# A change to a kernel

A Trainium2 kernel in Tile. Each change is traced through the code before it is run; then its result is given, and at the end why.

## The inputs

From the reference program:

~~~python
D_MODEL = 1024
BATCH = 1
SEQ = 512
DEPTH = 4
DEC_BATCH = 1
DEC_SEQ = 64
PAST_LEN = 512
CHUNK = 64
N_MIXERS = 3
N_HEADS = 16
N_KV_HEADS = 4
HEAD_DIM = 64
GQA_GROUP = N_HEADS // N_KV_HEADS
WINDOW = 128
WIN_CHUNKS = WINDOW // CHUNK
NUM_BUCKETS = 32
MAX_DISTANCE = 128
CONV_WIDTH = 31
MIX_BLOCK = 128
CMLP_GROUPS = 4
CMLP_DIM = 2 * D_MODEL
D_FF = 2816
FFN_CONV_WIDTH = 3
N_ATTN_LAYERS = (DEPTH + 2) // 3
N_CONV_LAYERS = (DEPTH + 1) // 3
N_CMLP_LAYERS = DEPTH // 3
RMS_EPS = 1e-6
LN_EPS = 1e-5
kernel_name = 'hybrid_chunk_causal_streaming_encoder_step'
~~~

The reference program's inputs, by name, type and shape:

~~~text
x_prompt: float32 [1, 512, 1024]
x_sample: float32 [1, 64, 1024]
cache_attn_k: float32 [2, 1, 128, 4, 64]
cache_attn_v: float32 [2, 1, 128, 4, 64]
state_conv: float32 [1, 1, 30, 1024]
state_ffn_conv: float32 [4, 1, 2, 5632]
rel_bias_table: float32 [32, 16]
norm_gain: float32 [4, 4, 1024]
attn_w_qkv: float32 [2, 1024, 1536]
attn_b_qkv: float32 [2, 1536]
attn_w_o: float32 [2, 1024, 1024]
attn_b_o: float32 [2, 1024]
attn_sinks: float32 [2, 16]
conv_w_pw1: float32 [1, 1024, 2048]
conv_b_pw1: float32 [1, 2048]
conv_w_dw: float32 [1, 31, 1024]
conv_b_dw: float32 [1, 1024]
conv_ln_g: float32 [1, 1024]
conv_ln_b: float32 [1, 1024]
conv_w_pw2: float32 [1, 1024, 1024]
conv_b_pw2: float32 [1, 1024]
cmlp_w_in: float32 [1, 1024, 4096]
cmlp_b_in: float32 [1, 4096]
cmlp_ln_g: float32 [1, 2048]
cmlp_ln_b: float32 [1, 2048]
cmlp_w_s: float32 [1, 4, 128, 128]
cmlp_b_s: float32 [1, 4, 128]
cmlp_w_out: float32 [1, 2048, 1024]
cmlp_b_out: float32 [1, 1024]
ffn_w_up: float32 [4, 1024, 5632]
ffn_w_dw: float32 [4, 3, 5632]
ffn_b_dw: float32 [4, 5632]
ffn_w_down: float32 [4, 2816, 1024]
~~~

## The kernel

This version passes the check below. Parts that the changes do not touch are left out, as marked.

~~~python
from contextlib import ExitStack
import concourse.bass as bass
import concourse.tile as tile
from concourse import mybir
from concourse.masks import make_identity
from concourse._compat import with_exitstack
F32 = mybir.dt.float32
F32R = mybir.dt.float32r
I32 = mybir.dt.int32
AF = mybir.ActivationFunctionType
ALU = mybir.AluOpType
AX = mybir.AxisListType
PSUM = bass.MemoryType.PSUM
DRAM = bass.MemoryType.DRAM
P = 128
D = 1024
KD = 8
NT = 576
HALF = ((0, 256), (256, 320))
FF = 2816
NF = 22
# ... lines 22 to 108 left out
FLAG = 2
# ... lines 110 to 131 left out
):
    nc = tc.nc
    V, S, G, T = nc.vector, nc.scalar, nc.gpsimd, nc.tensor
# ... lines 135 to 140 left out
    up = pool("ub", 4)
# ... lines 142 to 157 left out
    def u_tile(name, shape, dt=F32):
        return up.tile(shape, dt, tag="ub", name=name)
    def w_tile(name, shape, dt=F32):
        return wp.tile(shape, dt, tag="t", name=name)
# ... lines 162 to 166 left out
    G.tensor_tensor(ident4, ident[:, :32], ident[:, 32:64], ALU.add)
    for q in (64, 96):
        G.tensor_tensor(ident4, ident4, ident[:, q : q + 32], ALU.add)
# ... lines 170 to 173 left out
    def columns(name, pieces, n, tile_pool=None, tag="ct", bufs=2):
        pt = ms_tile(f"{name}_ps")
        ct = (tile_pool or sp).tile([P, n], F32, tag=tag, bufs=bufs, name=name)
        at, group, used, stage = 0, [], 0, None
# ... lines 178 to 188 left out
        for a in starts:
            stage = w_tile(f"{name}_r{a}", [P, P])
# ... lines 191 to 195 left out
                        to = to.rearrange("r (a b) -> r a b", a=src.shape[1])
                    nc.sync.dma_start(to, src[done : done + take])
                    m = max(m, used_ + take)
            T.transpose(pt[:, a : a + m], stage[:m], ident[:m, :m])
        S.copy(ct, pt[:, :n])
        return ct
    def gain(i, s, t):
        c = (i * 4 + s) * 8 + t
        return gains[0][:, c : c + 1]
    def weights(name, load, shape, eng=V):
        n = 1
        for s in shape:
            n *= s
        st = stp.tile([P, 1024], F32, tag="st", name=f"{name}_f")
        names = " ".join("abc"[: len(shape)])
        sizes = dict(zip("abc", shape))
        view = (lambda t: t[:, :n].rearrange(f"p ({names}) -> p {names}", **sizes))
        load(view(st))
        hi = whp.tile([P, 1024], F32R, tag="wh", name=f"{name}_h")
        lo = wlp.tile([P, 1024], F32R, tag="wl", name=f"{name}_l")
        for a in range(0, n, WCUT):
            e = min(n, a + WCUT)
            S.copy(hi[:, a:e], st[:, a:e])
            def low(eng=eng or V, a=a, e=e):
                eng.tensor_tensor(lo[:, a:e], st[:, a:e], hi[:, a:e].bitcast(F32), ALU.subtract)
            if eng:
                low()
            else:
                pending.append(low)
        return view(hi), view(lo)
    pending = []
    def lo_eng(n):
        return V if n >= POOLW else None
    def rows_cols(w, k0, nk, c0, ncol):
        return w[k0 * P : (k0 + nk) * P, c0 : c0 + ncol].rearrange("(k p) c -> p k c", p=P)
    def wload(name, w, k0, nk, c0, ncol, eng=V):
        def load(st):
            nc.sync.dma_start(st, rows_cols(w, k0, nk, c0, ncol))
        return weights(name, load, [nk, ncol], eng)
    def mm3(ps, items, start=0, stop=None):
        n = len(items)
        for i in range(start, n if stop is None else stop):
            (lh, ll), (rh, rl) = items[i]
# ... lines 239 to 244 stand in the diff
            if not made:
                made.append(mm_tile(name)[:m, :n])
            return made[0]
        return get
    class Product:
        def __init__(self, bank, items, w=0):
            self.bank, self.items, self.w = bank, items, w
        def all(self):
            mm3(self.bank(), self.items)
        def early(self, k):
            l, r = self.items[k]
            T.matmul(self.bank(), l[0], r[0], start=(k == 0), stop=False)
            T.matmul(self.bank(), l[self.w], r[1 - self.w], start=False, stop=False)
        def late(self):
            for k, (l, r) in enumerate(self.items):
                T.matmul(self.bank(), l[1 - self.w], r[self.w], start=False, stop=(k == len(self.items) - 1))
        def step(self, k):
            mm3(self.bank(), self.items, k, k + 1)
    def finish(parts):
        for part in parts:
            if part:
# ... lines 266 to 271 stand in the diff
        v, b = narrow("v"), narrow("b", I32)
        y = b.bitcast(F32)
        t, u, z, w, o, s1, s2 = (narrow(tag) for tag in ("t", "u", "z", "w", "o", "s1", "s2"))
        return o, [
            lambda: V.tensor_scalar(v, ps, scale, eps, ALU.mult, ALU.add),
            lambda: V.tensor_scalar(b, v.bitcast(I32), -0.5, 1597463007.0, ALU.mult, ALU.add),
            lambda: V.tensor_tensor(t, y, y, ALU.mult),
            lambda: V.scalar_tensor_tensor(u, t, -0.5 * 0.375, v, ALU.mult, ALU.mult),
            lambda: V.scalar_tensor_tensor(z, u, 1.5 * 0.375, y, ALU.add, ALU.mult),
            lambda: V.tensor_tensor(s1, z, z, ALU.mult),
            lambda: V.scalar_tensor_tensor(s2, s1, 1.0 / 0.375**2, v, ALU.mult, ALU.mult),
            lambda: V.scalar_tensor_tensor(w, s2, 10.0 / 3.0, s2, ALU.subtract, ALU.mult),
            lambda: V.scalar_tensor_tensor(o, w, 5.0, z, ALU.add, ALU.mult),
        ]
    def rsqrt(*args):
        o, steps = rsqrt_steps(*args)
        for step in steps:
            step()
        return o
    class RowSums:
        def __init__(self, name, hf, ps=None):
            self.ps, self.hf, self.first = ms_tile(f"{name}_c") if ps is None else ps, hf, True
        def add(self, parts, last, weight=None):
            columns = [(0, P, 0, 0), (0, P, 1, P)] + [(0, 64, 2, 256), (64, 64, 2, 192)] * self.hf
            ops = [(t, c) for t in parts for c in columns]
            for q, (t, (o, m, j, a)) in enumerate(ops):
                T.matmul(self.ps[o : o + m, j : j + 1], t[:, a : a + m], (ones if weight is None else weight)[:, :1], start=self.first, stop=(last and q >= len(ops) - 1 - self.hf))
                self.first = False
        def all(self, parts):
            self.add(parts, True)
            return self.ps[:, : 2 + self.hf]
    def spread(name, r, hf, ps=None, upper=False):
        ps = ms_tile(f"{name}_b") if ps is None else ps
        for j in range(2):
            T.matmul(ps[:, j * P : (j + 1) * P], r[:, j : j + 1].to_broadcast([P, P]), ident, start=True, stop=True)
        if hf == 1:
            a = 64 * upper
            T.matmul(ps[:, 256:320], r[a : a + 64, 2:3].to_broadcast([64, P]), ident[a : a + 64, a : a + 64], start=True, stop=True)
        return ps[:, : HALF[hf][1]]
    def half(t, hf):
        a, n = HALF[hf]
        return t[:, a : a + n]
    class Squares:
        def __init__(self, name, acc, hf, apart, new=w_tile):
            self.name, self.acc, self.hf, self.apart, self.new = name, half(acc, hf), hf, apart, new
            self.n, self.parts, self.rows = 0, [self.acc], None
        def add(self, src, eng=None):
# ... lines 319 to 325 left out
            else:
                q = self.new(f"{self.name}_sq{self.n}", [P, 320])[:, : HALF[self.hf][1]]
                square(q)
                if self.n < KD - self.apart:
                    G.tensor_tensor(self.acc, self.acc, q, ALU.add)
                else:
                    self.parts.append(q)
            self.n += 1
        def begin(self):
            self.rows = RowSums(self.name, self.hf)
            self.rows.add(self.parts[:-1], False)
            self.parts = self.parts[-1:]
        def sums(self):
            self.rows = self.rows or RowSums(self.name, self.hf)
            return self.rows.all(self.parts)
# ... lines 341 to 343 left out
    class BankSums:
        def __init__(self, name, acc, hf, new, tag=ms_tile):
            self.name, self.acc, self.hf, self.new, self.tag = name, half(acc, hf), hf, new, tag
            self.n, self.parts, self.ps = 0, [], None
        def add(self, src):
            q = self.new(f"{self.name}_sq{self.n + len(self.parts)}", [P, 320])[:, : HALF[self.hf][1]]
            S.activation(q, src, AF.Square)
            self.parts.append(q)
        def flush(self):
            if self.ps is None:
                self.ps = self.tag(f"{self.name}_c")
            for q in self.parts:
                g = 32 * (self.n % 4)
                T.matmul(self.ps[g : g + 32, : HALF[self.hf][1]], ones[:, :32], q, start=(self.n < 4), stop=(self.n >= 4))
                self.n += 1
            self.parts = []
        def copy(self):
            S.copy(self.acc, self.ps[:, : HALF[self.hf][1]])
        def sums(self):
            rows = RowSums(self.name, self.hf, self.ps)
            rows.add([self.acc], True, thirty2)
            return self.ps[:, : 2 + self.hf]
    x = [xp.tile([P, NT], F32, tag=f"x{t}", name=f"x{t}") for t in range(KD)]
    class Norm:
        def __init__(self, i, s):
# ... lines 369 to 374 left out
            self.R = cp.tile([P, NT], F32, tag="R", name=f"{n}_R")
# ... lines 376 to 380 left out
        def square(self, t, hf, eng=None):
            if self.sq[hf] is None:
                if (self.i, self.s) == (layers[0], 0):
                    self.sq[hf] = Squares(f"{self.name}_{hf}", self.acc, hf, 0)
                else:
                    self.sq[hf] = BankSums(f"{self.name}_{hf}", self.acc, hf, w_tile, ms_tile if hf else mm_tile)
            self.sq[hf].add(half(x[t], hf), *(eng,) * (eng is not None))
# ... lines 388 to 391 left out
        def spread(self, hf):
            S.copy(half(self.R, hf), spread(f"{self.name}_{hf}", self.r[hf], hf, self.sq[hf].ps))
# ... lines 394 to 397 left out
        def pair(self, k, hf):
            return half(self.hi[k], hf), half(self.lo[k], hf)
        def products(self, w, hf):
            return [((w[0][:, k], w[1][:, k]), self.pair(k, hf)) for k in range(KD)]
        def tokens(self, k, a, n):
            return self.hi[k][:, a : a + n], self.lo[k][:, a : a + n]
    class Output:
# ... lines 405 to 412 left out
        def psum(self, m, hf):
            return mm_tile(f"{self.name}_p{m}_{hf}")[:, : HALF[hf][1]]
        def evacuate(self, m, hf, ps, first, last, square=True):
            ys = half(self.y[m], hf)
            if not first:
                V.tensor_tensor(ys, ps, ys, ALU.add)
            elif self.bias is not None:
                S.activation(ys, ps, AF.Identity, bias=self.bias[:, m : m + 1])
            else:
                S.copy(ys, ps)
            if last and square:
                self.sq[hf].add(ys)
                if self.final:
                    S.activation(ys, ys, AF.Copy, scale=gain(self.i, self.s, m))
# ... lines 427 to 429 left out
        def block(self, name, wchunk, per, kt, first, last, tail=4, m0=0):
            for m0 in range(m0, KD, per):
                wh, wl = wchunk(m0)
                nk = wh.shape[1]
                def items(m, hf):
                    c = (m - m0) * P
                    return [((wh[:, k, c : c + P], wl[:, k, c : c + P]), kt(k, hf)) for k in range(nk)]
                for hf in range(2):
                    for m in range(m0, m0 + per):
                        if hf and last and m0 >= KD - tail:
                            self.left.append((m, items(m, hf)))
                            continue
                        ps = self.psum(m, hf)
                        mm3(ps, items(m, hf))
                        self.evacuate(m, hf, ps, first, last)
            self.first = first
        def late(self):
            def run(m, items):
                ps = self.psum(m, 1)
                mm3(ps, items)
                return lambda **kw: self.evacuate(m, 1, ps, self.first, True, **kw)
            return [lambda u=u: run(*u) for u in self.left]
    CONV_ENGINES = {mybir.EngineType.Activation, mybir.EngineType.DVE, mybir.EngineType.Pool, mybir.EngineType.PE}
# ... lines 453 to 455 left out
    ENGINES = {mybir.EngineType.DVE, mybir.EngineType.PE}
    def between(out, n, begun):
# ... lines 458 to 460 left out
        lows, parts, chains, rb = {}, [[], []], {}, {}
        at = {}
        def part(hf, j):
            made = parts[hf]
            while sum(len(p[0]) for p in made) <= j:
                made.append(next(begun[len(made)]))
# ... lines 467 to 470 left out
        def load(i):
            n0 = len(pending)
            next(begun[i // 2])
            lows[i] = pending[n0:]
            del pending[n0:]
        def do(kind, t):
# ... lines 477 to 482 left out
            elif kind == "Q":
                out.sq[1].add(half(out.y[out.left[t][0]], 1))
            elif kind == "G":
                out.sq[1].flush()
            elif kind == "F":
                out.sq[1].copy()
# ... lines 489 to 503 left out
            elif kind in "Xx":
                V.scalar_tensor_tensor(xs, ys, gain(out.i, out.s, t), xs, ALU.mult, ALU.add)
# ... lines 506 to 513 left out
            elif kind in "ao":
                n.sq["ao".index(kind)].copy()
# ... lines 516 to 518 left out
            elif kind in "qM":
                hf = "qM".index(kind)
                S.copy(half(n.R, hf), rb[n, hf])
            elif kind == "P":
                part(0, t).early(times("P", t))
            elif kind == "Z":
                part(0, t).late()
            elif kind == "U":
                part(1, t).step(times("U", t))
            else:
                parts["ef".index(kind)][t][1]()
        with tc.manual_schedule(engines={*ENGINES, mybir.EngineType.Activation}):
# ... lines 531 to 535 left out
    def after(out):
        xo = {}
        def turned(name, src, b, c):
            n = 128 if b < 4 else 64
            pt = mm_tile(name)
            for t in range(4):
                T.transpose(pt[:n, t * P : (t + 1) * P], src[c * 4 + t][:, b * P : b * P + n], ident)
            return pt[:n]
        def turn(b, c):
            xo[b, c] = b_tile(f"xo{b}_{c}", [P, 512])[: 128 if b < 4 else 64]
            S.copy(xo[b, c], turned(f"xo{b}_{c}_p", x, b, c))
        def store(b, c, pt):
# ... lines 548 to 551 left out
            if b == 4:
                q = b_tile(f"yo{b}_{c}", [P, 512])[:n]
                S.activation(q, pt, AF.Copy, scale=r)
                G.tensor_tensor(o, q, o, ALU.add)
            else:
                V.scalar_tensor_tensor(o, pt, r, o, ALU.mult, ALU.add)
            nc.sync.dma_start(dst[:, c * 512 : (c + 1) * 512], o)
        for b in range(5):
            for c in range(2):
                turn(b, c)
        pts = {}
        for u, products in enumerate(out.late()):
            evacuate = products()
            if u == 0:
                chain = out.scale_steps(0)
            evacuate()
# ... lines 568 to 587 left out
            n = 128 if b < 4 else 64
            src = x_prompt[0, b * P : (b + 1) * P] if b < 4 else x_sample[0]
            for c in range(2):
                pieces[b, c] = b_tile(f"xin{b}{c}", [P, 512])
        def start(blocks):
            for b in blocks:
                n = 128 if b < 4 else 64
                src = x_prompt[0, b * P : (b + 1) * P] if b < 4 else x_sample[0]
                for c in range(2):
                    nc.sync.dma_start(pieces[b, c][:n], src[:, c * 512 : (c + 1) * 512])
        return pieces, start
    def turn_x(pieces, blocks):
        for b in blocks:
            n = 128 if b < 4 else 64
            for c in range(2):
                pt = mm_tile(f"xt{b}_{c}")
                for t in range(4):
                    T.transpose(pt[:, t * P : t * P + n], pieces[b, c][:n, t * P : (t + 1) * P], ident[:n, :n])
                for t in range(4):
                    (V.tensor_copy if t % 2 else S.copy)(x[c * 4 + t][:, b * P : b * P + n], pt[:, t * P : t * P + n])
    FBLK = ((0, 2), (2, 4), (6, 4), (10, 4), (14, 4), (18, 4))
    def ffn(i):
        wd = ffn_w_dw[i].rearrange("w (c p) -> (w c) p", p=P)
        bd = ffn_b_dw[i].rearrange("(c p) -> c p", p=P)
        st = state_ffn_conv[i, 0].rearrange("w (c p) -> (w c) p", p=P)
        ct = columns(f"f{i}_ct", [(wd, 132), (bd, 44), (st, 88)], 264).rearrange("p (s c) -> p s c", c=44)
        fo = sp.tile([P, 2, 2, 44], F32, tag="fo", bufs=1, name=f"f{i}_fo")
        yield
        a_hi, a_lo = {}, {}
        w_up, w_down = ffn_w_up[i], ffn_w_down[i]
        def pair(p):
            n = f"f{i}_{p}"
            ws = []
            for q in range(2):
                ws.append(wload(f"{n}_w{q}", w_up, 0, KD, q * FF + p * P, P, lo_eng(p)))
                yield
            ub = []
            def begin():
                for q in range(2):
                    c = q * NF + p
                    ub.append(up.tile([P, 580], F32, tag="ub", name=f"{n}_ub{q}"))
                    G.memset(ub[q][:, 0:2], 0.0)
# ... lines 630 to 644 stand in the diff
                G.tensor_copy(fo[:, 0, :, c], ub[q][:, 512:514])
                G.tensor_copy(fo[:, 1, :, c], ub[q][:, 578:580])
                y = w_tile(f"{n}_c{q}", [P, 578])
                S.activation(y, ub[q][:, 2:580], AF.Identity, bias=ct[:, 3, c : c + 1], scale=ct[:, 2, c : c + 1])
                V.scalar_tensor_tensor(y, ub[q][:, 1:579], ct[:, 1, c : c + 1], y, ALU.mult, ALU.add)
                V.scalar_tensor_tensor(y, ub[q][:, 0:578], ct[:, 0, c : c + 1], y, ALU.mult, ALU.add)
                cv[q] = y
            S.activation(cv[0], cv[0], AF.Gelu_apprx_tanh)
            am = w_tile(f"{n}_a", [P, NT])
            V.tensor_tensor(am[:, 0:512], cv[0][:, 0:512], cv[1][:, 0:512], ALU.mult)
            V.tensor_tensor(am[:, 512:576], cv[0][:, 514:578], cv[1][:, 514:578], ALU.mult)
            a_hi[p] = b_tile(f"{n}_ah", [P, NT], F32R)
            a_lo[p] = b_tile(f"{n}_al", [P, NT], F32R)
            S.copy(a_hi[p], am)
            V.tensor_tensor(a_lo[p], am, a_hi[p].bitcast(F32), ALU.subtract)
        def block(b):
            k0, nk = FBLK[b]
            last = b == len(FBLK) - 1
            def wchunk(m0):
                return wload(f"f{i}_d{b}_{m0}", w_down, k0, nk, m0 * P, 256)
            def kt(k, hf):
                return half(a_hi[k0 + k], hf), half(a_lo[k0 + k], hf)
            out.block(f"f{i}_b{b}", wchunk, 2, kt, b == 0, last, tail=FTAIL)
        h = Norm(i, 2)
        begun = [pair(p) for p in range(2)]
        yield h, begun
# ... lines 671 to 677 stand in the diff
        while b < len(FBLK):
            if b == len(FBLK) - 1:
                yield
            block(b)
            b += 1
        yield out
        for s, dst in ((0, p_ffn_conv), (1, s_ffn_conv)):
            pt = ms_tile(f"f{i}_fo{s}")
            T.transpose(pt[:88, :P], fo[:, s].rearrange("p t c -> p (t c)"), ident)
            rows = sp.tile([88, P], F32, tag="forow", bufs=1, name=f"f{i}_fr{s}")
            S.copy(rows, pt[:88, :P])
            nc.sync.dma_start(dst[i, 0].rearrange("w (c p) -> (w c) p", p=P), rows)
    rel = []
    def relative_bias():
        if rel:
            return rel[0]
        table = cp.tile([32, 16], F32, tag="table", name="table")
        nc.sync.dma_start(table, rel_bias_table)
        oh = b_tile("onehot_sb", [32, LT])
        nc.sync.dma_start(oh, onehot)
        pb = ms_tile("bias_ps")
        T.matmul(pb[:16, :LT], table, oh, start=True, stop=True)
        bsb = b_tile("bias_sb", [16, LT])
        S.mul(bsb, pb[:16, :LT], 8.0)
        bias_1 = dp.tile([16, LT], F32, tag="bias1", name="bias_1")
        nc.sync.dma_start(bias_1, bsb)
        bias_r = dp.tile([P, 16 * LT], F32, tag="biasr", name="bias_r")
        nc.sync.dma_start(bias_r, bass.AP(bias_1.tensor, bias_1.offset, [[0, P], [1, 16 * LT]]))
        rel.append(bias_r)
        return bias_r
    def attention(i, j, late=False):
        n = f"t{i}"
        w_qkv, b_qkv, w_o = attn_w_qkv[j], attn_b_qkv[j], attn_w_o[j]
        qb = [dram(b_qkv, p * 512, [[64, 4], [256, 2], [1, 64]]) for p in range(2)]
        kb = b_qkv[1024:1280].rearrange("(c p) -> c p", p=P)
        ob = attn_b_o[j].rearrange("(c p) -> c p", p=P)
        ct = sp.tile([P, 18], F32, tag="ct", name=f"{n}_ct")
        vb = sp.tile([P, 256], F32, tag="mix", name=f"{n}_vb")
        sink = sp.tile([P, 2, 16], F32, tag="sink", name=f"{n}_sink")
        nsink = sp.tile([P, 2, 16], F32, tag="nsink", name=f"{n}_nsink")
        vt = [b_tile(f"{n}_v{c}", [P, 2, 256]) for c in range(3)]
        ks = b_tile(f"{n}_ks", [P, 2, 192])
        def constants():
            rows = w_tile(f"{n}_rows", [18, P])
            for p in range(2):
                nc.sync.dma_start(rows[p * 4 : p * 4 + 4].rearrange("g (s d) -> g s d", s=2), qb[p])
# ... lines 724 to 726 left out
            T.transpose(pt[:, :18], rows, ident[:18, :18])
            S.copy(ct, pt[:, :18])
# ... lines 729 to 741 left out
            for p in range(2):
                T.transpose(ptc[:, p * P : (p + 1) * P], ck[:, p * P : (p + 1) * P], ident)
            S.copy(ks[:, :, 0:128], ptc[:, :256].rearrange("p (a b) -> p a b", a=2))
        if not late:
            constants()
        yield constants
        def project(name, w, hf, bias, prompt, sample):
            ps = bank(name, n=HALF[hf][1])
            def evacuate():
                for dst, a, e in ((prompt, 0, 256), (sample, 256, 320))[: 1 + hf]:
                    V.tensor_tensor(dst, ps()[:, a:e], h.R[:, hf * 256 + a : hf * 256 + e], ALU.mult)
                    S.activation(dst, dst, AF.Identity, bias=bias)
            return Product(ps, h.products(w, hf)), evacuate
# ... lines 755 to 758 left out
        def value(b):
            m = 128 if b < 4 else 64
            ps = bank(f"{n}_vp{b}", m, 256)
            def evacuate():
                r = h.r[b // 2] if b < 4 else h.r[1]
                c = b % 2 if b < 4 else 2
                V.scalar_tensor_tensor(vtok(b), ps(), r[:m, c : c + 1], vb[:m], ALU.mult, ALU.add)
            return Product(ps, [(h.tokens(k, b * P, m), (wv[k // 4][0][:, k % 4], wv[k // 4][1][:, k % 4])) for k in range(KD)], 1), evacuate
        def together(parts):
            products, evacuations = zip(*parts)
            return products, lambda: [e() for e in evacuations]
        wk, wv = [], []
        def keys():
            for p in range(2):
                wk.append(wload(f"{n}_wk{p}", w_qkv, 0, KD, 1024 + p * P, P, V if late else lo_eng(0)))
                yield
            for hf in range(2):
                yield together([key(p, hf) for p in range(2)])
        def values():
            for c in range(2):
                wv.append(wload(f"{n}_wv{c}", w_qkv, 4 * c, 4, 1280, 256, V if late else lo_eng(1)))
                yield
            yield together([value(b) for b in range(2)])
            yield together([value(b) for b in range(2, 5)])
        h = Norm(i, 0)
        begun = [keys(), values()]
        yield h, begun
        finish(begun[0])
        ko = w_tile(f"{n}_ko", [P, 2, 256])
        pk = ms_tile(f"{n}_kop")
        for p in range(2):
            T.transpose(pk[:, p * P : (p + 1) * P], kt[p][:, 384:512], ident)
            T.transpose(pk[:64, 256 + p * P : 256 + (p + 1) * P], ks[:, p, 128:192], ident)
        S.copy(ko[:, 0], pk[:, :256])
        S.copy(ko[:64, 1], pk[:64, 256:512])
# ... lines 794 to 796 left out
        finish(begun[1])
# ... lines 798 to 800 left out
        ws, lows, turns = {}, {}, {}
        def split(key, *args):
            n0 = len(pending)
            ws[key] = weights(*args, None)
# ... lines 805 to 812 left out
        def query(p, g):
            hf = len(turns.setdefault((p, g), []))
            ps = mm_tile(f"{n}_qp{p}{g}{hf}")[:, : HALF[hf][1]]
            mm3(ps, h.products(ws[p, g], hf))
# ... lines 817 to 822 left out
        def query_turn(p, g):
# ... lines 824 to 827 left out
            for dst, a, e in parts_of(p, g, hf):
                V.tensor_tensor(dst, turns[p, g][hf][:, a:e], h.R[:, hf * 256 + a : hf * 256 + e], ALU.mult)
# ... lines 830 to 854 left out
        class Unit:
# ... lines 856 to 878 left out
            def scores(self):
                p, b, c, nk = self.p, self.b, self.c, self.nk
                k = self.next("S")
                if k == 0:
                    self.st = [w_tile(f"{self.name}_s{s}", [P, 2, 256]) for s in range(1 if self.smp else 2)]
                    self.mx = self.narrow("mx")
                    self.left = []
                for s in range(2):
                    ro = slice(64 * s, 64 * s + 64)
                    ps = mm_tile(f"{self.name}_sp{k}{s}")[:, :nk]
                    if self.smp:
                        T.matmul(ps, qs[ro, p, 2 * c : 2 * c + 2, :], ks[ro, p], start=True, stop=True)
                        self.left.append((s, ps, biases[self.group][1][:, s]))
                    else:
                        k0 = max(b - 1, 0) * P
                        T.matmul(ps, qt[p, 2 * c + k][ro, b * P : (b + 1) * P], kt[p][ro, k0 : k0 + nk], start=True, stop=True)
                        self.left.append((2 * s + k, ps, biases[self.group][0][s][:, k, 256 - nk : 256]))
            def maxima(self):
                j, ps, bias = self.left.pop(0)
                V.tensor_tensor_reduce(out=self.sc(j), in0=ps, in1=bias, scale=0.125, scalar=NEG, op0=ALU.add, op1=ALU.max, accum_out=self.mx[:, j : j + 1])
            def shift(self):
                self.nm, self.es = self.narrow("nm"), self.narrow("es")
                V.scalar_tensor_tensor(self.by_s(self.nm), self.by_s(self.mx), -1.0, self.of_sink(nsink), ALU.mult, ALU.min)
                V.tensor_tensor(self.by_s(self.es), self.of_sink(sink), self.by_s(self.nm), ALU.add)
# ... lines 903 to 909 left out
            def reciprocals(self):
                self.ri = self.narrow("ri")
                V.tensor_tensor(self.es, self.es, self.den, ALU.add)
# ... lines 913 to 919 left out
            def turn(self):
                k, nh = self.next("T"), self.nh
# ... lines 922 to 925 left out
                for j in range(nh):
                    T.transpose(pp[:kn, j * P : (j + 1) * P], self.sc(j)[:, k * P : k * P + kn], ident)
                self.turned.append((pp, kn))
            def keep(self):
                k, nh = self.next("P"), self.nh
                pp, kn = self.turned[k]
                pT = up.tile([P, 512], F32, tag="ub", name=f"{self.name}_pt{k}")
                S.copy(pT[:kn, : nh * P], pp[:kn, : nh * P])
                self.pT.append((pT, kn))
            def values(self):
                p, b, w = self.p, self.b, self.nh // 2 * P
                self.po = mm_tile(f"{self.name}_o")
                for k, (pT, kn) in enumerate(self.pT):
# ... lines 939 to 942 left out
                    for s in range(2):
                        hd = (2 * p + s) * 64
                        T.matmul(self.po[64 * s : 64 * s + 64, :w], v[:kn, hd : hd + 64], pT[:kn, s * w : (s + 1) * w], start=(k == 0), stop=(k == self.nkb - 1))
# ... lines 946 to 949 left out
            def high(self):
# ... lines 951 to 953 left out
                S.copy(o_hi[o][:, at], src)
# ... lines 955 to 968 left out
        def output_product(m):
            hf = len(first_half.setdefault(m, []))
            (wh, wl), c = ws["o", m // 2], m % 2 * P
# ... lines 972 to 975 left out
        def output_sum(m):
            hf = summed.get(m, 0)
            summed[m] = hf + 1
            V.tensor_scalar(half(out.y[m], hf), first_half[m][hf], out.bias[:, m : m + 1], None, ALU.add)
        units = {}
        def unit(u):
            if u not in units:
                units[u] = Unit(u)
            return units[u]
        def do(kind, at):
# ... lines 986 to 1001 left out
            else:
                t = unit(at)
                {
                    "S": t.scores, "m": t.maxima, "n": t.shift, "e": t.exp, "f": t.exp_sink, "r": t.reciprocals, "a": t.scale_vector,
                    "g": t.scale_gpsimd, "T": t.turn, "P": t.keep, "V": t.values, "o": t.high, "w": t.low,
                }[kind]()
        with tc.manual_schedule(engines=CONV_ENGINES):
# ... lines 1009 to 1012 left out
        yield
        def wchunk(m0):
            return weights(*output_load(1, m0))
        out.block(f"{n}_o", wchunk, 2, output_tile(1), False, True, tail=8)
        yield out
    NB = 606
    def conv_module(i, j):
        n = f"v{i}"
        rows = lambda a, k: (a[j].rearrange("(c p) -> c p", p=P), k)
        packs, at = [], 296
# ... lines 1023 to 1036 left out
        yield
# ... lines 1038 to 1043 left out
        class Gated:
            def __init__(self, c, hf, ws):
                self.c, self.hf, self.m = c, hf, f"{n}_{c}"
                self.ps = [bank(f"{self.m}_p{hf}{q}", n=HALF[hf][1]) for q in range(2)]
                self.products = [Product(self.ps[q], h.products(ws[q], hf)) for q in range(2)]
            def turn(self):
                self.t = []
                for q in range(2):
                    self.t.append(up.tile([P, 320], F32, tag="ub", name=f"{self.m}_t{self.hf}{q}")[:, : HALF[self.hf][1]])
                    V.tensor_tensor(self.t[q], self.ps[q](), half(h.R, self.hf), ALU.mult)
            def sigmoid(self):
                S.activation(self.t[1], self.t[1], AF.Sigmoid, bias=ct[:, 8 + self.c : 9 + self.c])
            def gate(self):
                c, g = self.c, gl[self.c]
                for to, a, e in ((30, 0, 256), (572, 256, 320))[: 1 + self.hf]:
                    to += 256 * self.hf * (a == 0)
                    V.scalar_tensor_tensor(g[:, to : to + e - a], self.t[0][:, a:e], ct[:, c : c + 1], self.t[1][:, a:e], ALU.add, ALU.mult)
            def all(self):
                self.turn()
                self.sigmoid()
                self.gate()
        def pointwise(c):
            ws = []
            for q in range(2):
                ws.append(weights_in(c, q, lo_eng(c)))
                yield
            begin_gated(c)
            for hf in range(2):
                half_ = Gated(c, hf, ws)
# ... lines 1073 to 1075 left out
                yield half_.products, half_.all
        cuts = ((0, 256), (256, NB))
        class Tile:
# ... lines 1079 to 1104 left out
            def vector(self):
# ... lines 1106 to 1109 left out
                else:
                    V.scalar_tensor_tensor(self.cv, g, w, self.cv, ALU.mult, ALU.add)
            def tensor(self):
# ... lines 1113 to 1116 left out
                for z, (a, e) in enumerate(cuts):
                    for q in range(4):
                        T.matmul(
# ... lines 1120 to 1122 left out
            def tensor_end(self):
                pc = self.pc
                T.matmul(pc[0][:, :256], ident, about[:, :256], start=False, stop=True)
                T.matmul(pc[1][:, :256], ident, about[:, 256:512], start=False, stop=False)
                T.matmul(pc[1][:, 286:350], ident, about[:, 512:], start=False, stop=True)
            def join(self):
                d = b_tile(f"{self.m}_d", [P, NT])
                ds[self.c] = d
                for z, b, a, e in ((0, 0, 0, 256), (1, 0, 256, 512), (1, 286, 542, NB)):
                    t0 = a - 30 * (a == 542)
                    V.tensor_tensor(d[:, t0 : t0 + e - a], self.pc[z][:, b : b + e - a], self.cv[:, a:e], ALU.add)
            def state(self):
# ... lines 1135 to 1138 left out
                T.transpose(pt[:30, 0:P], g[:, 512:542], ident)
                T.transpose(pt[:30, P : 2 * P], g[:, 606:636], ident)
            def rows(self):
                c, pt = self.c, self.pt
                S.copy(po[c // 2][:, :, (c % 2) * P : (c % 2 + 1) * P], pt[:30, : 2 * P].rearrange("p (a b) -> p a b", a=2))
# ... lines 1144 to 1149 left out
            def squares(self):
                if not squared:
                    sums.extend(mm_tile(f"{n}_sums{hf}") for hf in range(2))
                for z, (a, e) in enumerate(((0, 256), (256, NT))):
                    for at, t in enumerate((ds[self.c], self.sq)):
                        T.matmul(
# ... lines 1156 to 1158 left out
                squared.add(self.c)
        def centre():
            ps = [mm_tile(f"{n}_f{hf}")[:, : HALF[hf][1]] for hf in range(2)]
            for hf in range(2):
                for at, d in enumerate(ds.values()):
                    T.matmul(ps[hf], ones, half(d, hf), start=(at == 0), stop=(at == len(ds) - 1))
            yield
            for hf in range(2):
                S.mul(half(about, hf), ps[hf], -1.0 / (len(ds) * P))
            yield
            for d in ds.values():
                V.tensor_tensor(d, d, about, ALU.add)
            yield
# ... lines 1172 to 1174 left out
        begun = [pointwise(c) for c in range(2)]
        yield h, begun
        for g in begun:
            finish(g)
        r_steps = h.rest
        about = b_tile(f"{n}_about", [P, NT])
        sums = []
        tiles, ws, out_ws, lows, steps = {}, {}, {}, {}, []
# ... lines 1183 to 1191 left out
        def do(kind, c):
            if kind == "K":
                S.activation(sp.tile([P, 1], F32, tag="mu", name=f"{n}_silu"), ones[:, :1], AF.Silu)
            elif kind == "R":
# ... lines 1196 to 1199 left out
                else:
                    S.copy(half(h.R, 1), steps.pop())
# ... lines 1202 to 1205 left out
            elif kind == "h":
                q = len(ws.setdefault(c, []))
                load(c, c, ws, f"{n}_{c}_w{q}", conv_w_pw1[j], 0, KD, q * D + c * P, P)
# ... lines 1209 to 1214 left out
            elif kind == "x":
# ... lines 1216 to 1218 left out
                if not hs or not hs[-1].products:
                    hs.append(Gated(c, len(hs), ws[c]))
                hs[-1].products.pop(0).all()
            elif kind in "tig":
                at = place.get((kind, c), 0)
                place[kind, c] = at + 1
                {"t": Gated.turn, "i": Gated.sigmoid, "g": Gated.gate}[kind](halves[c][at])
# ... lines 1226 to 1233 left out
        with tc.manual_schedule(engines=CONV_ENGINES):
# ... lines 1235 to 1247 left out
        with tc.manual_schedule(engines={*ENGINES, mybir.EngineType.Activation}):
            rb, db, chains, dr = {}, {}, [], {}
            for hf in range(2):
                w, nb = HALF[hf][1], 2 + hf
                both = b_tile(f"{n}_both{hf}", [P, w])
                S.copy(both, sums[hf][:, :w])
                ps = ms_tile(f"{n}_both{hf}_t")
                for q, at in enumerate((0, P, 192)[:nb]):
                    T.transpose(ps[:, q * P : (q + 1) * P], both[:, at : at + P], ident)
                s1, s2 = (ps[:, : nb * P].rearrange("p (b c) -> p b c", c=P)[:, :, at] for at in (0, 64))
                dm, d2, vr, dr[hf] = (sp.tile([P, 3], F32, tag=tag, name=f"{n}_{tag}{hf}")[:, :nb] for tag in ("dm", "d2", "vr", "dr"))
                r, steps_ = rsqrt_steps(f"{n}_s{hf}", vr, nb, 1.0 / D, 1e-5)
# ... lines 1260 to 1268 left out
            def spread_both(hf):
                ps = [ms_tile(f"{n}_rd{hf}")] if hf == 0 else [mm_tile(f"{n}_rd{hf}{q}") for q in range(2)]
                for q, to in enumerate((rb, dr)):
                    at = 256 * q * (hf == 0)
                    db[hf, q] = spread("", to[hf], hf, ps[-q * hf][:, at : at + HALF[hf][1]], True)
            spread_both(0)
            work = []
            def centred(c, hf):
                t = w_tile(f"{n}_n{c}{hf}", [P, 320])[:, : HALF[hf][1]]
# ... lines 1278 to 1282 left out
                S.copy(half(c_hi[c], hf), t)
# ... lines 1284 to 1290 left out
            def products(ms, hf, k):
                for m in ms:
                    if k == 0:
                        po[m, hf] = out.psum(m, hf)
                    wh, wl = wchunk(m)
                    mm3(po[m, hf], [((wh[:, q], wl[:, q]), kt(q, hf)) for q in range(KD)], k, k + 1)
            def evacuate(ms, hf):
                for m in ms:
                    out.evacuate(m, hf, po[m, hf], True, True)
            po = {}
            todo = [(c, hf) for hf in range(2) for c in range(KD)]
            for q in range(2 * KD + LNLAG):
# ... lines 1303 to 1310 left out
                if 0 <= q < KD:
                    products(range(4), 0, q)
                elif q >= KD:
                    products(range(OUTER), 1, q - KD)
                if q == KD - 1 + EV:
                    evacuate(range(4), 0)
            evacuate(range(OUTER), 1)
            for m in range(OUTER, 4):
                for k in range(KD):
                    products([m], 1, k)
                evacuate([m], 1)
        out.sq[1].flush()
        yield
        out.block(f"{n}_o", wchunk, 1, kt, True, True, tail=LTAIL, m0=4)
        yield out
    def chunk_mlp(i, j):
# ... lines 1327 to 1330 left out
        wss = w_tile(f"{n}_wss", [P, 4, P])
        nc.sync.dma_start(wss, cmlp_w_s[j].rearrange("g i j -> i g j"))
        pt = ms_tile(f"{n}_wsp")
        for g in range(4):
            T.transpose(pt[:, g * P : (g + 1) * P], wss[:, g], ident)
        S.copy(wsT, pt.rearrange("p (g i) -> p g i", g=4))
# ... lines 1337 to 1341 left out
        T.matmul(pt, ones, wsT.rearrange("p g i -> p (g i)"), start=True, stop=True)
        S.copy(wsum, pt.rearrange("p (g i) -> p g i", g=4))
        yield
# ... lines 1345 to 1349 left out
        def v_cols(c):
            wv = []
            for q in range(2):
                wv.append(wload(f"{n}_wv{c}{q}", w_in, 4 * q, 4, 2048 + c * 256, 256, lo_eng(c)))
                yield
            bias = w_tile(f"{n}_bv{c}", [P, 256])
            nc.sync.dma_start(bias, dram(cmlp_b_in[j], 2048 + c * 256, [[0, P], [1, 256]]))
            for hf, blocks in enumerate(((0, 1), (2, 3, 4))):
                ps, products = {}, []
                for b in blocks:
                    m = 128 if b < 4 else 64
                    ps[b] = bank(f"{n}_vp{c}{b}", m, 256)
                    products.append(Product(ps[b], [(h.tokens(k, b * P, m), (wv[k // 4][0][:, k % 4], wv[k // 4][1][:, k % 4])) for k in range(KD)], 1))
                def evacuate(hf=hf, blocks=blocks, ps=ps):
                    for b in blocks:
                        m = 128 if b < 4 else 64
                        rc = b % 2 if b < 4 else 2
                        vs = v[b, c // 2][:m, (c % 2) * 256 : (c % 2 + 1) * 256]
                        V.scalar_tensor_tensor(vs, ps[b](), h.r[hf][:m, rc : rc + 1], bias[:m], ALU.mult, ALU.add)
                        S.activation(vs, vs, AF.Gelu_apprx_tanh)
                        if c % 2:
                            V.bn_stats(stats[:m, b, c // 2], v[b, c // 2][:m])
                yield products, evacuate
        h = Norm(i, 0)
        begun = [v_cols(c) for c in range(2)]
        yield h, begun
        for c in range(8):
            finish(begun[c] if c < 2 else v_cols(c))
# ... lines 1378 to 1382 left out
        rs = rsqrt(f"{n}_r", mv[:, :, 1], 5, 1.0, 1e-5)
# ... lines 1384 to 1393 left out
        for c in range(4):
            gb, bb, vo = (w_tile(f"{n}_{q}{c}", [64, 512]) for q in ("lg", "lb", "vo"))
# ... lines 1396 to 1398 left out
            G.tensor_tensor(vo, vo, bb, ALU.add)
# ... lines 1400 to 1403 left out
        def u_tile(c):
            m = f"{n}_u{c}"
            w = wload(f"{m}_w", w_in, 0, KD, c * P, P)
            us[c] = u = up.tile([P, NT], F32, tag="ub", name=m)
            for hf in range(2):
                ps = mm_tile(f"{m}_p{hf}")[:, : HALF[hf][1]]
                mm3(ps, [((w[0][:, k], w[1][:, k]), h.pair(k, hf)) for k in range(KD)])
                V.tensor_tensor(half(u, hf), ps, half(h.R, hf), ALU.mult)
            S.activation(u, u, AF.Gelu_apprx_tanh, bias=ct[:, c : c + 1])
        def gate_tile(c):
            m, g, u = f"{n}_u{c}", c // 4, us[c]
            gate = up.tile([P, NT], F32, tag="ub", name=f"{m}_g")
            shift = sp.tile([P, P], F32, tag="shift", name=f"{m}_t")
            V.scalar_tensor_tensor(shift, wsum[:, g], ct[:, 40 + c : 41 + c], bsb[:, g], ALU.mult, ALU.add)
            gain_ = ct[:, 24 + c : 25 + c]
            cc = slice((c % 4) * P, (c % 4 + 1) * P)
            for hf in range(2):
                pg = mm_tile(f"{m}_g{hf}")
                for b in range(2):
                    T.matmul(pg[:, b * P : (b + 1) * P], v[hf * 2 + b, g][:, cc], wsT[:, g], start=True, stop=True)
                if hf:
                    T.matmul(pg[:, 256:320], v[4, g][:64, cc], wsT[0:64, g, 0:64], start=True, stop=True)
                blocks = lambda t: t.rearrange("p (b i) -> p b i", b=2)
                V.scalar_tensor_tensor(
                    blocks(gate[:, hf * 256 : hf * 256 + 256]), blocks(pg[:, :256]), gain_, shift[:, None, :].to_broadcast([P, 2, P]), ALU.mult, ALU.add
                )
                if hf:
                    V.scalar_tensor_tensor(gate[:, 512:576], pg[:, 256:320], gain_, shift[:, 0:64], ALU.mult, ALU.add)
            G.tensor_tensor(u, u, gate, ALU.mult)
            a_tile = (lambda name: w_tile(name, [P, NT], F32R)) if c < 8 else (lambda name: b_tile(name, [P, NT], F32R))
            a_hi[c], a_lo[c] = a_tile(f"{m}_ah"), a_tile(f"{m}_al")
            S.copy(a_hi[c], u)
            V.tensor_tensor(a_lo[c], u, a_hi[c].bitcast(F32), ALU.subtract)
        MBLK = ((0, 2), (2, 2), (4, 2), (6, 2), (8, 4), (12, 4))
        def block(b):
            k0, nk = MBLK[b]
            last = b == len(MBLK) - 1
            per = 8 // nk
            def wchunk(m0):
                return wload(f"{n}_wo{b}{m0}", w_out, k0, nk, m0 * P, per * P)
            def kt(k, hf):
                return half(a_hi[k0 + k], hf), half(a_lo[k0 + k], hf)
            out.block(f"{n}_o{b}", wchunk, per, kt, b == 0, last, tail=8)
        b = 0
        for c in range(16 + MLAG):
            if c < 16:
                u_tile(c)
            if c >= MLAG:
                gate_tile(c - MLAG)
                if b < len(MBLK) - 1 and c - MLAG == min(sum(MBLK[b]) + 0, 15):
                    block(b)
                    b += 1
        while b < len(MBLK):
            if b == len(MBLK) - 1:
                yield
            block(b)
            b += 1
        yield out
    def first(h, begun, constants):
# ... lines 1463 to 1466 left out
        for _ in range(2):
            next(begun[0])
# ... lines 1469 to 1473 left out
        parts = [next(begun[0])]
        for p in parts[0][0]:
            p.all()
# ... lines 1477 to 1480 left out
        for _ in range(2):
            next(begun[1])
        h.stats(0)
        parts[0][1]()
        products, evacuate = next(begun[1])
        for p in products:
            p.all()
        evacuate()
# ... lines 1489 to 1495 left out
    for at, i in enumerate(layers):
# ... lines 1497 to 1500 left out
    for sub, later in zip(subs, subs[1:] + [None]):
# ... lines 1502 to 1507 left out
        finish(sub)
# ... lines 1509 to 1521 left out
def _onehot():
    import numpy as np
    a = np.zeros((32, LT), np.float32)
    for bucket, (lo, hi) in BUCKETS.items():
        a[bucket, lo + 255 : hi + 256] = 1.0
    return a
def kernel(**inputs):
# ... lines 1529 to 1533 left out
    for name in _INS:
        a = np.ascontiguousarray(inputs[name])
        arrays[f"in_{name}_dram"] = a
        args.append(nc.dram_tensor(f"in_{name}_dram", a.shape, mybir.dt.from_np(a.dtype), kind="ExternalInput").ap())
    a = _onehot()
    arrays["onehot_dram"] = a
    args.append(nc.dram_tensor("onehot_dram", a.shape, F32, kind="ExternalInput").ap())
    for i, shape in enumerate(_OUTS):
        args.append(nc.dram_tensor(f"out_{i}_dram", shape, F32, kind="ExternalOutput").ap())
# ... lines 1543 to 1546 left out
~~~

## The check

Each version is built for the chip and then run in the instruction-level simulator with its race detector on. The run must end, and the outputs must be finite and agree with the reference within bounds. A version can fail by a data race, a semaphore race, a deadlock, NaN or inf, wrong values, a read of memory that it has not written, or a refusal by the build. The simulator fills memory that was never written with NaN and refuses most reads of bytes that still belong to an earlier tile. Tile gives a tile its slot at its first write; tiles of one tag take their slots in the order in which the code first writes them, while other ready work may be reordered; a deadlock over slots is found when the kernel is built. The race detector takes semaphore waits and drains, with what follows from them, as order. Queue order serves between TensorE's matmuls and transposes, except in the row-tile case below; on another engine it does not order a compute instruction's write after an earlier compute instruction's read, whatever the distance. It also counts as data races, when nothing orders them, two engines on one PSUM bank and 32-partition quadrant, reads included; two matmuls from different row tiles of one tiling mode into one bank and quadrant; and two Pool instructions in which different Q7 cores both read or both write the same 16 partitions, the cores being counted from each operand's start partition. A wait on an engine's compute instruction covers its earlier compute instructions. Most reads of SBUF or PSUM bytes last written under another tensor's name are refused, padding included.

## Change 1, to the kernel above

~~~diff
--- before.py
+++ after.py
@@ -239,6 +239,14 @@
             T.matmul(ps, lh, rh, start=(i == 0), stop=False)
             T.matmul(ps, lh, rl, start=False, stop=False)
             T.matmul(ps, ll, rh, start=False, stop=(i == n - 1))
+    def mm3_halves(ps, items):
+        units = [[u for (lh, ll), (rh, rl) in its for u in ((lh, rh), (lh, rl), (ll, rh))] for its in items]
+        n = len(units[0])
+        for u in range(n):
+            for at in range(len(ps)):
+                l, r = units[at][u]
+                for q in range(2):
+                    T.matmul(ps[at][q](), l[64 * q : 64 * q + 64], r[64 * q : 64 * q + 64], start=(u == 0), stop=(u == n - 1))
     def bank(name, m=P, n=512):
         made = []
         def get():
@@ -266,6 +274,11 @@
                 for product in part[0]:
                     product.all()
                 part[1]()
+    def finish_halves(parts):
+        for part in parts:
+            if part:
+                mm3_halves(part[2], [p.items for p in part[0]])
+                part[1](part[2])
     def rsqrt_steps(name, ps, n, scale, eps):
         def narrow(tag, dt=F32):
             return sp.tile([P, 5], dt, tag=f"rq_{tag}", name=f"{name}_{tag}")[:, :n]
@@ -630,15 +643,24 @@
                     G.tensor_copy(ub[q][:, 514:516], ct[:, 4:6, c])
             for hf in range(2):
                 ps = [bank(f"{n}_p{hf}{q}", n=HALF[hf][1]) for q in range(2)]
-                def evacuate(hf=hf, ps=ps):
+                two = [[ps[q], bank(f"{n}_r{hf}{q}", n=HALF[hf][1])] for q in range(2)]
+                def evacuate(two=None, hf=hf, ps=ps):
                     if hf == 0:
                         begin()
                     for q in range(2):
                         b = 2 + hf * 256
+                        if two:
+                            t = w_tile(f"{n}_s{hf}{q}", [P, 320])[:, : HALF[hf][1]]
+                            S.copy(t, two[q][1]())
+                            V.tensor_tensor(t, ps[q](), t, ALU.add)
+                            V.tensor_tensor(ub[q][:, b : b + 256], t[:, :256], h.R[:, hf * 256 : hf * 256 + 256], ALU.mult)
+                            if hf == 1:
+                                V.tensor_tensor(ub[q][:, 516:580], t[:, 256:320], h.R[:, 512:576], ALU.mult)
+                            continue
                         V.tensor_tensor(ub[q][:, b : b + 256], ps[q]()[:, :256], h.R[:, hf * 256 : hf * 256 + 256], ALU.mult)
                         if hf == 1:
                             V.tensor_tensor(ub[q][:, 516:580], ps[q]()[:, 256:320], h.R[:, 512:576], ALU.mult)
-                yield [Product(ps[q], h.products(ws[q], hf)) for q in range(2)], evacuate
+                yield [Product(ps[q], h.products(ws[q], hf)) for q in range(2)], evacuate, two
             cv = [None, None]
             for q in range(2):
                 c = q * NF + p
@@ -671,7 +693,10 @@
         out = Output(i, 3)
         b = 0
         for p in range(NF):
-            finish(begun[p] if p < 2 else pair(p))
+            if p < 2:
+                finish(begun[p])
+            else:
+                finish_halves(pair(p))
             if b < len(FBLK) - 2 and p == sum(FBLK[b]) - 1 + FLAG:
                 block(b)
                 b += 1
~~~

### Trace

1. The diff, hunk by hunk.
- Hunk 1 adds `mm3_halves`: each 128-row product is split into two 64-row matmuls, rows `0:64` into `ps[at][0]()` and rows `64:128` into `ps[at][1]()`. It touches float32r operands, PE row tiles and the PSUM tag behind `mm_tile`.
- Hunk 2 adds `finish_halves`: it passes `part[2]` to `mm3_halves` and to the evacuation.
- Hunk 3 adds `two`, a second lazy `bank` per (hf, q), and an evacuation branch with a new `w_tile` `t` (tag "t"), an `S.copy` from PSUM, a `V` add, and the multiplies by `h.R` into `ub`. The yield becomes a triple.
- Hunk 4 sends pairs p = 2..21 through `finish_halves`; pairs 0 and 1 keep `finish`.

2. Does the triple break the old consumers? `finish` uses `part[0]` and `part[1]()`, so `two=None` and the old branch runs. `between` uses `p[0]` and `parts[...][t][1]()`. The line `products, evacuate = next(begun[1])` in `first` unpacks two values, but the caller of `first` is left out; its `constants` argument matches `yield constants` in `attention`, whose generators still yield two. For pairs 0 and 1 the `_r` banks are never called, so `mm_tile` never makes them. The bare `yield`s give `None`, which `if part:` skips.

3. Are the sums right? `items` holds two lists (q gate = 0, 1) of KD = 8 products. `units` gives n = 24: u = 0 is (lh0, rh0), u = 1 is (lh0, rl0), u = 2 is (ll0, rh0), u = 12 is (lh4, rh4), and u = 23 is (ll7, rh7). These are the three terms of `mm3`. The operand `l = w[0][:, k]` is [128, 128] and `l[64:128]` is [64, 128]; `r` is [128, 256] or [128, 320], sliced on the same partitions. The output is [128, 256] or [128, 320] fp32, at most 1280 bytes, inside one 2 KiB bank. Each bank has `start` at u = 0 and `stop` at u = 23, and holds one group. Low rows plus high rows make the full contraction, and `V.tensor_tensor(t, ps[q](), t, ALU.add)` forms it, since `two[q][0]` is `ps[q]` and `made` returns the same tile.

4. Are the 64-row operands legal? The Trainium skill, TensorE: Matmul & The Clock Gate, states that the row tile position must match the start partition of `lhsT` and `rhs`, at 0/32/64/96, and that the column position follows the output's start. Here both operands start at 0 or both at 64, and the output starts at partition 0. The positions (0,0) and (64,0) meet that rule. For float32r under row tiling, the Trainium skill does not say. The printed lines hold no rule against it; it stays an unknown.

5. Do two row tiles write one bank within a part? The order for u = 0 is: A = `p{hf}0` rows 0, B = `r{hf}0` rows 64, C = `p{hf}1` rows 0, D = `r{hf}1` rows 64. Each tile receives one row tile only, and the four tiles are live together, so they take four different banks. No conflict arises inside a part.

6. Do two row tiles meet through a reused slot? The next part takes four more `mm_tile` slots, and a slot that held B (rows 64) can next hold a tile written from rows 0. The slot is released only after its readers. B's reader is `S.copy(t, two[q][1]())`, which waits by semaphore on B's last matmul; the new first write waits on that copy. The chain matmul → ScalarE → matmul is made of waits, so the row-tile exception to queue order is not relied on. A and C close likewise through the `V` add. The full-row matmuls of `block(b)` follow the same release chain.

7. Do two engines meet on one bank? ScalarE reads only B and D, VectorE reads only A and C. Each reads after u = 23, which is the last TensorE write there. `V.tensor_tensor(t, ps[q](), t, ALU.add)` has one PSUM input; the Trainium skill, PSUM — Partial Sum Buffer, allows at most one per VectorE instruction. GpSimd touches no PSUM.

8. Who writes `t` before it is read? `S.copy` fills the whole slice [128, 256] or [128, 320]. The add reads and writes that same range in place. The multiplies read `t[:, :256]` and, for hf = 1, `t[:, 256:320]`, all written. For hf = 0, b = 2 gives `ub[:, 2:258]` with `R[:, 0:256]`; for hf = 1, b = 258 gives `ub[:, 258:514]` with `R[:, 256:512]`, then `ub[:, 516:580]` with `R[:, 512:576]`. These equal the old ranges. The add-then-multiply on VectorE is a read after write on a tracked tile, for which Tile places the wait. All SBUF inputs start at partition 0, so no quadrant hang applies.

9. Can the PSUM slots deadlock? In code order a part now has four `mm_tile` tiles live at once instead of two, because none of A to D is read before u = 23. The slot count is in left-out lines. The printed lines give a lower bound: `products(range(4), 0, q)` in `conv_module` steps four `out.psum` tiles through k together, and `Output.psum` uses `mm_tile`, so at least four slots exist. Is any slot held across the FFN loop? `h.sq[0]` of Norm(i, 2) uses `mm_tile` for hf = 0, and its last printed reader is the copy into `n.R`, done inside `between`. `block(b)` in the loop has `b < 4`, so `last` is false, no `sq.add` runs, and each `ps` is evacuated at once. The hf = 1 part waits only on the hf = 0 evacuation, which is earlier in code order and needs no PSUM slot.

10. Can tag "t" deadlock or overflow? `t` is [128, 320], smaller than `y` [128, 578], so the slot size is unchanged. Per pair the order is s00, s01, s10, s11, then c0, c1, a. Each `t` is freed by its multiplies, which need the `ub` tiles from `begin()`; tag "ub" has 4 slots and uses 2 per pair as before. The old peak, c0, c1 and `am` live together, is three tiles, and `am` is freed by `a_hi`/`a_lo` without needing any later `t`. The tag's count is left out, but one free slot suffices for each `t`. No SBUF is added.

11. Does accuracy move? The only difference is one more fp32 add of two partial sums, far below the float32r split's own error.

12. Weighing. No fault is certain on any schedule. The open points are a build refusal of float32r at row tile 64 (step 4) and the unseen slot count (step 9), and the printed lines support neither as a failure. The riskiest new access is the rows-64 matmul running beside the rows-0 matmul; it is closed by `two = [[ps[q], bank(f"{n}_r{hf}{q}", ...)] ...]`, which gives each row tile its own bank. The forecast is that the version passes.

Verdict before the run: it passes the check (chance of passing: 77 in 100).

### Result

The version passed the check. It also gave the right result on a Trainium2 chip.

## Why change 1 passed

A near version failed with a data race:

~~~text
PsumBankConflict: PSUM bank conflict (core 0): PE WRITE(f0_2_p01_3452) and the earlier PE WRITE(f0_2_p01_3452) both use PSUM bank 5, partitions 0-31, and nothing orders them: the earlier instruction is PE instruction #1605 and engine PE is only synchronized with PE instructions through #1544. PSUM collision: two Tensor Engine matmuls from different row tiles (stationary operands at SBUF partitions 64 and 0, tiling mode 64x128) write the same PSUM bank quadrant (partitions 0-127 and 0-127) without ordering. The PE array runs different row tiles of one tiling mode concurrently; on trn2 this is NRT error 1004 (PSUM_COLLISION) at 4 or more fp32 columns per matmul and silently wrong sums at 1-2 c [cut]
~~~

From that version to this one (the hunks that bear on the fault; 2 others are left out):

~~~diff
--- before.py
+++ after.py
@@ -240,16 +240,12 @@
             T.matmul(ps, lh, rl, start=False, stop=False)
             T.matmul(ps, ll, rh, start=False, stop=(i == n - 1))
-    def mm3_both(ps, items):
+    def mm3_halves(ps, items):
         units = [[u for (lh, ll), (rh, rl) in its for u in ((lh, rh), (lh, rl), (ll, rh))] for its in items]
-        n = len(units[0]) - 1
-        for turn in range(2):
-            for u in range(n):
+        n = len(units[0])
+        for u in range(n):
+            for at in range(len(ps)):
+                l, r = units[at][u]
                 for q in range(2):
-                    at = q ^ turn
-                    l, r = units[at][u]
-                    T.matmul(ps[at], l[64 * q : 64 * q + 64], r[64 * q : 64 * q + 64], start=(not turn and u == 0), stop=(turn == 1 and u == n - 1))
-            if not turn:
-                for at in range(2):
-                    T.matmul(ps[at], *units[at][n], start=False, stop=False)
+                    T.matmul(ps[at][q](), l[64 * q : 64 * q + 64], r[64 * q : 64 * q + 64], start=(u == 0), stop=(u == n - 1))
     def bank(name, m=P, n=512):
         made = []
@@ -647,13 +644,22 @@
             for hf in range(2):
                 ps = [bank(f"{n}_p{hf}{q}", n=HALF[hf][1]) for q in range(2)]
-                def evacuate(hf=hf, ps=ps):
+                two = [[ps[q], bank(f"{n}_r{hf}{q}", n=HALF[hf][1])] for q in range(2)]
+                def evacuate(two=None, hf=hf, ps=ps):
                     if hf == 0:
                         begin()
                     for q in range(2):
                         b = 2 + hf * 256
+                        if two:
+                            t = w_tile(f"{n}_s{hf}{q}", [P, 320])[:, : HALF[hf][1]]
+                            S.copy(t, two[q][1]())
+                            V.tensor_tensor(t, ps[q](), t, ALU.add)
+                            V.tensor_tensor(ub[q][:, b : b + 256], t[:, :256], h.R[:, hf * 256 : hf * 256 + 256], ALU.mult)
+                            if hf == 1:
+                                V.tensor_tensor(ub[q][:, 516:580], t[:, 256:320], h.R[:, 512:576], ALU.mult)
+                            continue
                         V.tensor_tensor(ub[q][:, b : b + 256], ps[q]()[:, :256], h.R[:, hf * 256 : hf * 256 + 256], ALU.mult)
                         if hf == 1:
                             V.tensor_tensor(ub[q][:, 516:580], ps[q]()[:, 256:320], h.R[:, 512:576], ALU.mult)
-                yield [Product(ps[q], h.products(ws[q], hf)) for q in range(2)], evacuate
+                yield [Product(ps[q], h.products(ws[q], hf)) for q in range(2)], evacuate, two
             cv = [None, None]
             for q in range(2):
~~~

The change was most exposed where `T.matmul(ps[at][q](), l[64 * q : 64 * q + 64], ...)` runs row tiles 0 and 64 side by side. The Trainium skill, PSUM — Partial Sum Buffer, states that two row tiles must not access one bank at once and that software must keep them apart. `two = [[ps[q], bank(f"{n}_r{hf}{q}", ...)] ...]` does so: the row index picks the tile, so each of a part's four tiles takes 24 matmuls from one row tile. The halves meet only in `V.tensor_tensor(t, ps[q](), t, ALU.add)`, after `S.copy` has read the other bank.

The near version wrote `ps[at]` with `at = q ^ turn`. Tile `ps[1]` took rows 64 in turn 0 and rows 0 in turn 1, with only TensorE instructions between them, a full-row matmul among these. The message names `f0_2_p01`, which is that tile for pair 2, hf 0, in bank 5, with stationary operands at partitions 64 and 0. PE was synchronized only through #1544, short of #1605. Queue order does not count across row tiles of one tiling mode in one bank and quadrant, and message and skill page agree. The kernel before the change wrote the same `_p` tiles with full-row matmuls only, where queue order serves. The split version also gave the right result on the chip; no chip run of the near version is shown.

The trace in hindsight. Steps 5 and 6 decided it: within a part each bank receives one row tile, and a reused slot waits on its ScalarE or VectorE reader. No step that bears on the race is false. Step 11 is too narrow: besides the added fp32 add, the split regroups each contraction by 64-row halves, and no printed line supports its comparison with the float32r split's error; the outputs stayed within the bounds. The build and the chip run settle step 4's doubt: float32r operands at row tile 64 are accepted and correct here. The build settles the slot doubts of steps 9 and 10. Step 2 rested on the left-out caller of `first`, step 9 on the left-out `mm_tile` count and `between` schedule, and step 10 on the left-out count of tag "t".

To carry over. When a matmul's contraction is split into 64-row slices, list for each PSUM tile which row tiles write it over the whole group. A tile written from both partition 0 and partition 64 by matmuls of one tiling mode, in the same quadrants, is not ordered by the TensorE queue, so each row tile needs its own bank, or a wait or an explicit drain between them.
